# A change to a kernel

A Trainium2 kernel in raw Bass for eight cores. Each change is traced through the code before it is run; then its result is given, and at the end why.

## The inputs

From the reference program:

~~~python
D_MODEL = 1024
BATCH = 8
SEQ = 4096
DEPTH = 4
POOL_WIDTH = D_MODEL // 2
POOL_WINDOWS = (2, 4, 8, 16)
N_POOL_GROUPS = 4
POOL_GROUP = POOL_WIDTH // N_POOL_GROUPS
POOL_MAX_WINDOW = 16
CONV_WIDTH = D_MODEL // 2
CONV_KERNEL = 31
LRU_WIDTH = D_MODEL
LRU_HEADS = 4
LRU_BLOCK = LRU_WIDTH // LRU_HEADS
LRU_CONV = 4
LRU_C = 8.0
N_BRANCHES = 3
IN_WIDTH = 2 * POOL_WIDTH + 3 * CONV_WIDTH + 2 * LRU_WIDTH + N_BRANCHES * D_MODEL
EPS = 1e-6
kernel_name = "hybrid_pool_conv_rglru_gated_trunk"
def setup_inputs(seed: int = 0) -> dict:
    key = jax.random.key(seed)
    ks = jax.random.split(key, 24)
    f32 = jnp.float32
    def nrm(k, shape, fan_in):
        return jax.random.normal(k, shape, f32) * (fan_in ** -0.5)
    def small(k, shape, s=0.01):
        return jax.random.normal(k, shape, f32) * s
    a0 = jax.random.uniform(ks[17], (DEPTH, LRU_WIDTH), f32, 0.9, 0.999)
    sig = a0 ** (1.0 / LRU_C)
    lru_lambda = jnp.log(sig) - jnp.log1p(-sig)
    return {
        "x": jax.random.normal(ks[0], (BATCH, SEQ, D_MODEL), f32),
        "norm_pre": 1.0 + small(ks[1], (DEPTH, D_MODEL), 0.05),
        "w_in": nrm(ks[2], (DEPTH, D_MODEL, IN_WIDTH), D_MODEL),
        "pool_w": nrm(ks[3], (DEPTH, N_POOL_GROUPS, POOL_GROUP, POOL_GROUP), POOL_GROUP),
        "pool_scale": 1.0 + small(ks[4], (DEPTH, POOL_WIDTH), 0.05),
        "w_pool_out": nrm(ks[5], (DEPTH, POOL_WIDTH, D_MODEL), POOL_WIDTH),
        "conv_dw": nrm(ks[6], (DEPTH, CONV_KERNEL, CONV_WIDTH), CONV_KERNEL),
        "conv_b": small(ks[7], (DEPTH, CONV_WIDTH)),
        "conv_ln_g": 1.0 + small(ks[8], (DEPTH, CONV_WIDTH), 0.05),
        "conv_ln_b": small(ks[9], (DEPTH, CONV_WIDTH)),
        "w_conv_out": nrm(ks[10], (DEPTH, CONV_WIDTH, D_MODEL), CONV_WIDTH),
        "lru_conv_w": nrm(ks[11], (DEPTH, LRU_CONV, LRU_WIDTH), LRU_CONV),
        "lru_conv_b": small(ks[12], (DEPTH, LRU_WIDTH)),
        "lru_wa": nrm(ks[13], (DEPTH, LRU_HEADS, LRU_BLOCK, LRU_BLOCK), LRU_BLOCK),
        "lru_ba": small(ks[14], (DEPTH, LRU_WIDTH)),
        "lru_wx": nrm(ks[15], (DEPTH, LRU_HEADS, LRU_BLOCK, LRU_BLOCK), LRU_BLOCK),
        "lru_bx": small(ks[16], (DEPTH, LRU_WIDTH)),
        "lru_lambda": lru_lambda,
        "w_lru_out": nrm(ks[18], (DEPTH, LRU_WIDTH, D_MODEL), LRU_WIDTH),
        "w_out": nrm(ks[19], (DEPTH, D_MODEL, D_MODEL), D_MODEL),
        "norm_post": 1.0 + small(ks[20], (DEPTH, D_MODEL), 0.05),
    }
~~~

## The kernel

This version passes the check below. Parts that the changes do not touch are left out, as marked.

~~~python
import numpy as np
import concourse.bass as bass
import concourse.mybir as mybir
from concourse.bass_utils import run_bass_kernel_spmd
F32 = mybir.dt.float32
F32R = mybir.dt.float32r
BF16 = mybir.dt.bfloat16
AF = mybir.ActivationFunctionType
ALU = mybir.AluOpType
D = 1024
SEQ = 4096
DEPTH = 4
T = 512
NKT = 8
INW = 7680
EPS = 1e-6
NVL = 132
NCONST = 1952
NPH = 4
NG = 16
NSH = 9
HIST = 8
CH = 4096
RING = 5
NSQ = 5
NBF = 6
NCF = 2
NPK = 23
PK_USED = [CH] * 15 + [512, CH, CH, CH, CH, CH, CH, CH]
NSC = 27
SC_USED = PK_USED + [CH] * 4
SETS = {AF.Silu: (1,), AF.Tanh: (1, 2), AF.Exp: (3, 2), AF.Ln: (3,)}
class Op:
    __slots__ = ("eng", "fn", "deps", "order", "sig", "val", "dma_key", "uid", "cost", "lat", "table",
                 "succ", "left", "ready", "due")
    def __init__(self, eng, fn, dma_key=None, uid=0, cost=0.3, lat=0.0, table=()):
        self.eng = eng
        self.fn = fn
# ... lines 39 to 44 left out
        self.cost = cost
        self.lat = lat
        self.table = table
        self.succ = []
        self.left = 0
        self.ready = 0.0
        self.due = 1e18
class Prog:
    ENGS = ("pe", "act", "dve", "pool", "sp")
# ... lines 54 to 59 left out
    def _dep(self, op, prod, raw):
# ... lines 61 to 67 left out
        if prod not in op.deps:
            op.deps.append(prod)
    def add(self, eng, fn, reads=(), writes=(), dma_key=None, cost=0.3, lat=0.0, table=()):
        self.n += 1
        op = Op(eng, fn, dma_key, self.n, cost, lat, table)
        for k in reads:
            b = self.bufs.setdefault(k, {"w": [], "r": []})
            for w in b["w"]:
                self._dep(op, w, True)
        for k in writes:
            b = self.bufs.setdefault(k, {"w": [], "r": []})
            for w in b["w"]:
                self._dep(op, w, False)
            for r in b["r"]:
                self._dep(op, r, False)
        for k in reads:
            self.bufs[k]["r"].append(op)
        for k in writes:
            b = self.bufs[k]
            b["w"] = [op]
            b["r"] = []
        self.all.append(op)
        return op
    def arrange(self):
# ... lines 92 to 107 left out
        wait = {e: [] for e in self.ENGS}
        table = 0
        dma_free = 0.0
        for o in self.all:
            if o.left == 0:
                wait[o.eng].append(o)
        done = 0
        self.span = 0.0
        while done < len(self.all):
            best, at = None, 1e18
            for e in self.ENGS:
                if wait[e]:
                    x = max(free[e], min(o.ready for o in wait[e]))
                    if x < at:
                        best, at = e, x
            assert best is not None, "no order"
            ready = [o for o in wait[best] if o.ready <= at + 1e-9]
            if best == "act":
                o = min(ready, key=lambda o: (o.due + (6.0 if o.table and table not in o.table else 0.0), o.uid))
# ... lines 127 to 143 left out
            for s in o.succ:
                s.ready = max(s.ready, at + cost if s.eng == best == "pe" else end + (0.15 if s.eng != best else 0.07))
                s.left -= 1
                if s.left == 0:
                    wait[s.eng].append(s)
    def emit(self, nc, sems, final_waits):
        for e in self.ENGS:
# ... lines 151 to 158 left out
        engs = {"pe": "tensor", "act": "scalar", "dve": "vector", "pool": "gpsimd", "sp": "sync"}
        def run(ename):
            def body(eng):
                waited = {}
                for op in self.ops[ename]:
                    need = {}
                    for d in op.deps:
                        key = d.dma_key if d.dma_key is not None else d.eng
                        need[key] = max(need.get(key, 0), d.val)
                    for key, val in need.items():
                        if waited.get(key, 0) >= val:
                            continue
                        eng.wait_ge(sems[key], val)
                        waited[key] = val
                    ins = op.fn(eng)
                    if op.dma_key is not None:
                        ins.then_inc(sems[op.dma_key], 16)
                    elif op.sig:
                        ins.then_inc(sems[ename], 1)
                if ename == "sp":
                    for key in final_waits:
                        if key in self.dma_cnt:
                            eng.wait_ge(sems[key], self.dma_cnt[key])
            return body
        with nc.Block() as block:
# ... lines 184 to 186 left out
def build_nc(n_tiles=SEQ // T, depth=DEPTH, debug=False):
    ntok = n_tiles * T
    nc = bass.Bass("TRN2", target_bir_lowering=False, dynamic_dma_scratch_size=1024)
    xT = nc.dram_tensor("xT", [NKT, 128, ntok], F32, kind="ExternalInput").ap()
    wpk = nc.dram_tensor("wpk", [depth, NPK, 128, CH], F32, kind="ExternalInput").ap()
    vecs_d = nc.dram_tensor("vecs", [128, DEPTH * NVL], F32, kind="ExternalInput").ap()
    cst_d = nc.dram_tensor("cst", [128, NCONST], F32, kind="ExternalInput").ap()
    oT = nc.dram_tensor("oT", [NKT, 128, ntok], F32, kind="ExternalOutput").ap()
    wsc = nc.dram_tensor("wsc", [depth, NSC, 128, CH], BF16, kind="Internal").ap()
    xsc = nc.dram_tensor("xsc", [NKT, 128, ntok], F32, kind="Internal").ap()
    P = Prog()
    import contextlib
    es = contextlib.ExitStack()
    with es:
        def sb(name, shape, dt):
            return es.enter_context(nc.sbuf_tensor(name, shape, dt))
        X = sb("X", [128, 2, NKT, T], F32)
        H = sb("H", [128, 2, NKT, T], BF16)
        UP = sb("UP", [128, 4, T], BF16)
        UC = sb("UC", [128, 4, T], BF16)
        UL = sb("UL", [128, 8, T], BF16)
        MB = sb("MB", [128, 8, T], BF16)
        M = sb("M", [128, 8, T], F32)
        RSTD = sb("RSTD", [128, 2, T], F32)
        PTOKS = sb("PTOKS", [128, T], BF16)
        HST = sb("HST", [128, 8], F32)
        C = sb("C", [128, 4, NPH, 128], BF16)
        CP = sb("CP", [128, NG, HIST + 128], BF16)
        SIL = MB[:, 0:4, :].rearrange("p f (g n) -> p f g n", g=4)
        M8 = sb("M8", [128, NG, NPH, 32], BF16)
        TAP = sb("TAP", [128, NG * NSH * NPH], BF16)
        EB = sb("EB", [128, 32], BF16)
        BONES = sb("BONES", [128, 128], F32R)
        R = sb("R", [128, 8, T + 4], BF16)
        FP = sb("FP", [128, 12, T], F32)
        FS = sb("FS", [128, 2, T], F32)
        PT = sb("PT", [128, 4, T], BF16)
        BP = sb("BP", [128, NBF, T], BF16)
        RNG = sb("RNG", [128, RING, CH], BF16)
        VEC = sb("VEC", [128, DEPTH * NVL], F32)
        DV = sb("DV", [128, DEPTH * 40], F32)
        TMPV = sb("TMPV", [128, 4 * 32], F32)
        ONES = sb("ONES", [128, 128], F32R)
        EPSD = sb("EPSD", [128, 4], F32)
        SQ = sb("SQ", [128, NSQ, T], F32R)
        LNA = sb("LNA", [128, 4, T], F32R)
        CF = sb("CF", [128, NCF, T], F32)
        BAND = sb("BAND", [128, 12, 128], BF16)
        PS = es.enter_context(nc.psum_tensor("PS", [128, 8, T], F32))
        dma_keys = (["xi0", "xi1", "xo0", "xo1", "vec", "cst", "cst1", "cst3", "tap", "cn", "pw"] + [f"xf{i}" for i in range(NKT)] + [f"xl{i}" for i in range(NKT)] + [f"cp{i}" for i in range(4)] + [f"wb{i}" for i in range(RING)]
                    + [f"ring{i}" for i in range(RING)] + [f"rc{i}" for i in range(RING)] + [f"wc{i}" for i in range(4)])
        sems = {k: es.enter_context(nc.semaphore(k)) for k in ["pe", "act", "dve", "pool", "sp"] + dma_keys}
        rot = {"b": 0, "p": 0, "c": 0, "q": 0, "wc": 0}
        def turn(kind, n):
            i = rot[kind] % n
            rot[kind] += 1
            return i
        def btile():
            i = turn("b", NBF)
            return BP[:, i, :], f"BP{i}"
        def qtile():
            i = turn("q", NSQ)
            return SQ[:, i, :], f"SQ{i}"
        def pbank():
            i = turn("p", 7)
            return PS[:, i, :], f"PS{i}"
        def mm(out, lhsT, rhs, start, stop, reads, writes, n=512):
            return P.add("pe", lambda e: e.matmul(out, lhsT, rhs, start=start, stop=stop), reads, writes,
                         cost=0.0025 + n * 0.00042, lat=0.2)
        def act(out, in_, func, reads, writes, bias=None, scale=None, n=512):
            kw = {}
            if bias is not None:
                kw["bias"] = bias
            if scale is not None:
                kw["scale"] = scale
            return P.add("act", lambda e: e.activation(out, in_, func, **kw), reads, writes,
                         cost=0.06 + n * 0.00086, lat=0.2, table=SETS.get(func, ()))
        def vcost(eng, n):
            return 0.1 + n * 0.0011 if eng == "dve" else 0.2 + n * 0.0021
        def tt(eng, out, in0, in1, op, reads, writes, n=512):
            return P.add(eng, lambda e: e.tensor_tensor(out, in0, in1, op), reads, writes, cost=vcost(eng, n), lat=0.1)
        def ts(eng, out, in0, s1, op0, reads, writes, s2=None, op1=None, n=512):
            if op1 is None:
                return P.add(eng, lambda e: e.tensor_scalar(out, in0, s1, None, op0), reads, writes, cost=vcost(eng, n), lat=0.1)
            return P.add(eng, lambda e: e.tensor_scalar(out, in0, s1, s2, op0, op1), reads, writes, cost=vcost(eng, n), lat=0.1)
        def stt(out, in0, scalar, in1, op0, op1, reads, writes, n=512):
            return P.add("dve", lambda e: e.scalar_tensor_tensor(out, in0, scalar, in1, op0, op1), reads, writes,
                         cost=vcost("dve", n), lat=0.1)
        def cp(eng, out, in_, reads, writes, n=512):
            return P.add(eng, lambda e: e.tensor_copy(out, in_), reads, writes, cost=vcost(eng, n), lat=0.1)
        def dma(out, in_, key, reads, writes, eng="sp", mb=1.0):
            return P.add(eng, lambda e: e.dma_start(out=out, in_=in_), reads, writes, dma_key=key,
                         cost=1.0 if eng == "pool" else 0.1, lat=3.5 * mb)
        dma(VEC[:], vecs_d[:, :], "vec", [], ["VEC"], mb=0.4)
        dma(BAND[:].rearrange("p a b -> p (a b)"), cst_d[:, 256:1792], "cst1", [], ["BAND"], eng="pool", mb=0.5)
        dma(EB[:], cst_d[:, 1792:1824], "cst3", [], ["EB"], eng="pool", mb=0.1)
        P.add("dve", lambda e: e.memset(FS[:, 0, 0:128], 1.0), [], ["FS0"], cost=0.2)
        cp("dve", ONES[:], FS[:, 0, 0:128], ["FS0"], ["ONES"], n=128)
        P.add("dve", lambda e: e.memset(FS[:, 1, 0:128], 0.0), [], ["FS1"])
        for q in range(NPH):
            P.add("dve", lambda e, q=q: e.memset(FS[q * 32:(q + 1) * 32, 1, q * 32:(q + 1) * 32], 1.0), [], ["FS1"])
        cp("dve", BONES[:], FS[:, 1, 0:128], ["FS1"], ["BONES"], n=128)
        P.add("pool", lambda e: e.memset(EPSD[:, 0:1], float(D * EPS)), [], ["EPSD"])
# ... lines 290 to 292 left out
        EPSH = sb("EPSH", [128, 1], F32)
# ... lines 294 to 314 left out
        def taps(l):
            dma(TAP[:], wpk[l, 15, :, 512:512 + NG * NSH * NPH], "tap", [], ["TAP"], eng="pool", mb=0.3)
        def last_shift(l):
            tt("dve", M8[:].rearrange("p g q f -> p (g q) f"), EB[:].unsqueeze(1).broadcast_to([128, 64, 32]),
               TAP[:, 512:576].unsqueeze(2).broadcast_to([128, 64, 32]), ALU.mult, ["EB", "TAP"], ["M8"], n=2048)
        nslot = [0]
        def next_chunk(l, t, c):
# ... lines 322 to 343 left out
            return RNG[:, s, :], key
        def fold(l):
            wt, wtk = RNG[:, nslot[0] % RING, :], f"RNG{nslot[0] % RING}"
            dma(wt, wpk[l, 0], f"rc{nslot[0] % RING}", [], [wtk], eng="pool", mb=2)
            nslot[0] += 1
            s = nslot[0] % RING
            out, ok = RNG[:, s, :], f"RNG{s}"
            nslot[0] += 1
            pw, pwk = btile()
            dma(pw, wpk[l, 15, :, 0:512], "pw", [], [pwk], eng="pool", mb=0.3)
            for kt in range(NKT):
                ps, pk = pbank()
                for g in range(4):
                    mm(ps[:, g * 128:(g + 1) * 128], wt[:, g * 1024 + kt * 128:g * 1024 + (kt + 1) * 128], pw[:, g * 128:(g + 1) * 128],
                       True, True, [wtk, pwk], [pk], n=128)
                act(out[:, kt * 512:(kt + 1) * 512], ps, AF.Copy, [pk], [ok])
            dma(wsc[l, 0], out, f"wb{s}", [ok], [f"WSC{l}_0"])
            return out, ok
        def cast_weights(l, c, when):
            used = SC_USED[c]
            q = turn("wc", 4)
            dma(wsc[l, c, :, 0:used], wpk[l, c, :, 0:used], f"wc{q}", [when], [f"WSC{l}_{c}", f"WCQ{q}"], eng="pool",
                mb=3 * used / 4096.0)
        SUMB = (PS[:, 7, :], "PS7")
        class NormSum:
            def __init__(self):
                self.n = 0
                self.tiles = []
                self.ready = []
            def add(self, src, reads):
                a, k = qtile()
                act(a, src, AF.Square, reads, [k])
                self.tiles.append((a, k))
                self.n += 1
                if self.n % 2 == 0:
                    self.join(self.n // 2 - 1, 2)
                if self.n % 4 == 0:
                    self.ready.append(self.tiles.pop())
            def join(self, i, n):
                (a, ak), (b, bk) = self.tiles[-2:]
                tt("pool", b, a.bitcast(F32), b.bitcast(F32), ALU.add, [ak, bk], [bk])
                self.tiles.pop(-2)
                if self.n % 4 == 0:
                    (a, ak), (b, bk) = self.tiles[-2:]
                    tt("pool", b, a.bitcast(F32), b.bitcast(F32), ALU.add, [ak, bk], [bk])
                    self.tiles.pop(-2)
            def step(self, i):
                a, k = self.ready[i]
                mm(SUMB[0], ONES[:], a, i == 0, i == NKT // 4 - 1, ["ONES", k], [SUMB[1]])
        def colsum(tiles, ones, onek):
            ps, pk = pbank()
            for i, (a, k) in enumerate(tiles):
                mm(ps, ones[:], a, i == 0, i == len(tiles) - 1, [onek, k], [pk])
            return ps, pk
        def rsqrt_of(out, ok, ps, pk, eps):
            act(out, ps, AF.Ln, [pk, "EPSD"], [ok], bias=eps)
            act(out, out, AF.Exp, [ok], [ok], scale=-0.5)
        def proj(w, wk, ncol, src, srck, nk=NKT):
            ps, pk = pbank()
            for kt in range(nk):
                mm(ps, w[:, kt, ncol:ncol + 128], src[:, kt, :], kt == 0, kt == nk - 1, [srck(kt), wk], [pk])
            return ps, pk
        class Tile:
            def __init__(self, l, t):
# ... lines 408 to 413 left out
                self.Hs = H[:, self.par]
            def vcol(self, off, i=0):
                return VEC[:, self.vb + off + i:self.vb + off + i + 1]
            def dcol(self, off, i=0):
                return DV[:, self.db + off + i:self.db + off + i + 1]
            def xk(self, i):
                return f"X{self.par}_{i}"
            def hk(self, i):
                return f"H{self.par}_{i}"
            def chunk(self, c, nk=NKT):
                w, wk = next_chunk(self.l, self.t, c)
                return w[:, 0:nk * (SC_USED[c] // nk)].rearrange("p (k f) -> p k f", k=nk), wk
            def hproj(self, w, wk, ncol):
                return proj(w, wk, ncol, self.Hs, self.hk)
            def load(self):
                src = xT if self.l == 0 else xsc
                if self.l == self.t == 0:
                    for k in range(NKT):
                        dma(self.Xs[:, k, :], src[k, :, self.tok], f"xf{k}", [], [self.xk(k)], mb=0.25)
                    return
                dma(self.Xs, src[:, :, self.tok].rearrange("k p t -> p k t"), f"xi{self.par}",
                    [f"XD{self.t}"], [self.xk(k) for k in range(NKT)], mb=2)
            def front(self):
                ns = NormSum()
                for kt in range(NKT):
                    ns.add(self.Xs[:, kt, :], [self.xk(kt)])
                yield
                ns.step(0)
                yield
                ns.step(1)
                ps, pk = SUMB
                rs = RSTD[:, 0, :]
                rsqrt_of(rs, "RS0", ps, pk, EPSD[:, 0:1])
                for kt in range(NKT):
                    stt(self.Hs[:, kt, :], self.Xs[:, kt, :], self.dcol(0, kt), rs, ALU.mult, ALU.mult,
                        [self.xk(kt), f"DVh{self.l}", "RS0"], [self.hk(kt)])
            def glu(self):
                allcp = [f"CP{p}_{g}" for p in range(4) for g in range(4)]
                if self.t == 0:
                    P.add("pool", lambda e: e.memset(CP[:, :, 0:HIST], 0.0), [], allcp)
                else:
                    cp("pool", CP[:, :, 0:HIST], CP[:, :, 128:128 + HIST], allcp, allcp, n=NG * HIST)
                w2, k2 = self.chunk(2)
                w3, k3 = self.chunk(3)
                for ft in range(4):
                    psv, pkv = self.hproj(w2, k2, ft * 128)
                    psg, pkg = self.hproj(w3, k3, ft * 128)
                    f, fk = FS[:, ft % 2, :], f"FS{ft % 2}"
                    f3 = f.rearrange("p (q n) -> p q n", q=NPH)
                    act(f3, psg.rearrange("p (n q) -> p q n", q=NPH), AF.Tanh, [pkg], [fk], scale=0.5)
                    stt(C[:, ft], f3, 1.0, psv.rearrange("p (n q) -> p q n", q=NPH), ALU.add, ALU.mult, [pkv, fk], [f"C{ft}"])
                for g4 in range(4):
                    for p in range(NPH):
                        dma(CP[p * 32:(p + 1) * 32, g4:NG:4, HIST:HIST + 128], C[g4 * 32:(g4 + 1) * 32, :, p, :], f"cp{g4}",
                            [f"C{f}" for f in range(4)], [f"CP{p}_{g4}"], mb=0.03)
            def rval(self):
                if self.t == 0:
                    P.add("pool", lambda e: e.memset(R[:, :, 0:3], 0.0), [], [f"R{f}" for f in range(8)])
                    P.add("pool", lambda e: e.memset(HST[:], 0.0), [], [f"HST{f}" for f in range(8)])
                else:
                    cp("pool", R[:, :, 0:3], R[:, :, T:T + 3], [f"R{f}" for f in range(8)], [f"R{f}" for f in range(8)], n=24)
                for half in range(2):
                    w, wk = self.chunk(5 + half)
                    for f4 in range(4):
                        ft = half * 4 + f4
                        ps, pk = self.hproj(w, wk, f4 * 128)
                        act(R[:, ft, 3:3 + T], ps, AF.Copy, [pk], [f"R{ft}"])
                        yield
            def pval(self):
                w, wk = fold(0) if self.l == self.t == 0 else next_chunk(self.l, self.t, 0)
                w = w.rearrange("p (k f) -> p k f", k=NKT)
                if self.t > 0:
                    cp("pool", PTOKS[:], PT[:, 3, :], ["PT3"], ["PTOKS"])
                for t4 in range(4):
                    ps, pk = pbank()
                    for kt in range(NKT):
                        mm(ps, self.Hs[:, kt, t4 * 128:(t4 + 1) * 128], w[:, kt, :], kt == 0, kt == NKT - 1,
                           [self.hk(kt), wk], [pk])
                    act(PT[:, t4, :], ps, AF.Copy, [pk], [f"PT{t4}"])
            def gate(self, c, dst, name, base=0):
                w, wk = self.chunk(c)
                for f in range(4):
                    ps, pk = self.hproj(w, wk, f * 128)
                    act(dst[:, base + f, :], ps, AF.Silu, [pk], [f"{name}{base + f}"])
# ... lines 498 to 509 left out
            def conv(self, ft):
                w, wk0 = next_chunk(self.l, self.t, 23 + ft)
                ps, pk = pbank()
                for g4 in range(4):
                    g = ft * 4 + g4
                    for m in range(NSH):
                        wm, wk = (w[:, (g4 * 8 + m) * 128:(g4 * 8 + m + 1) * 128], wk0) if m < 8 else (
                            M8[:, g].rearrange("p q f -> p (q f)"), "M8")
                        mm(ps[:, g4 * 128:(g4 + 1) * 128], wm, CP[:, g, HIST - m:HIST - m + 128], m == 0, m == NSH - 1,
                           [f"CP{p}_{g4}" for p in range(4)] + [wk], [pk], n=128)
                cb = VEC[:, self.vb + 20 + ft * 4:self.vb + 24 + ft * 4].unsqueeze(2).broadcast_to([128, 4, 128])
                tt("dve", LNA[:, ft, :].rearrange("p (g n) -> p g n", g=4), ps.rearrange("p (g n) -> p g n", g=4), cb, ALU.add,
                   [pk, "VEC"], [f"LNA{ft}"])
            def lnorm(self):
                csq = []
                for ft in range(4):
                    a2, a2k = qtile()
                    act(a2, LNA[:, ft, :].bitcast(F32), AF.Square, [f"LNA{ft}"], [a2k])
                    csq.append((a2, a2k))
                psm, pkm = colsum([(LNA[:, ft, :], f"LNA{ft}") for ft in range(4)], BONES, "BONES")
                pss, pks = colsum(csq, BONES, "BONES")
                s1, s2 = FS[:, 0, 256:384], FS[:, 1, 256:384]
                for ps, pk, i, s in ((psm, pkm, 0, s1), (pss, pks, 1, s2)):
                    act(FS[:, i, 0:256], ps[:, 0:256], AF.Copy, [pk], [f"FS{i}"], n=256)
                    tt("dve", FS[:, i, 0:256], FS[:, i, 0:256], ps[:, 256:512], ALU.add, [pk, f"FS{i}"], [f"FS{i}"], n=256)
                    tt("dve", s, FS[:, i, 0:128], FS[:, i, 128:256], ALU.add, [f"FS{i}"], [f"FS{i}"], n=128)
                q = FS[:, 1, 384:512]
                tt("dve", q, s1, s1, ALU.mult, ["FS0"], ["FS1"], n=128)
                stt(s2, s2, 512.0, q, ALU.mult, ALU.subtract, ["FS1"], ["FS1"], n=128)
                act(s2, s2, AF.Ln, ["FS1", "EPSD"], ["FS1"], bias=EPSD[:, 1:2], scale=1.0 / (512.0 * 512.0), n=128)
                act(s2, s2, AF.Exp, ["FS1"], ["FS1"], scale=-0.5, n=128)
                for ft in range(4):
                    x = LNA[:, ft, :].bitcast(F32).rearrange("p (g n) -> p g n", g=4)
                    a, ak = M[:, 4 + ft, :].rearrange("p (g n) -> p g n", g=4), f"M{4 + ft}"
                    stt(a, s1.unsqueeze(1).broadcast_to([128, 4, 128]), -1.0 / 512.0, x, ALU.mult, ALU.add,
                        [f"LNA{ft}", "FS0"], [ak])
                    tt("dve", a, a, s2.unsqueeze(1).broadcast_to([128, 4, 128]), ALU.mult, [ak, "FS1"], [ak])
                    for g4 in range(4):
                        g = ft * 4 + g4
                        act(SIL[:, ft, g4, :], a[:, g4, :], AF.Silu, [ak, "VEC"] + ([f"MB{ft}"] if g4 else []),
                            [f"SIL{g}"] + ([] if g4 else [f"MB{ft}"]), bias=self.vcol(52, g), scale=self.vcol(36, g), n=128)
                for g4 in range(4):
                    for q in range(NPH):
                        dma(C[g4 * 32:(g4 + 1) * 32, :, q, :], SIL[q * 32:(q + 1) * 32, :, g4, :], "cn",
                            [f"SIL{f * 4 + g4}" for f in range(4)] + [f"MB{f}" for f in range(4)], [f"CN{q}_{g4}"], mb=0.03)
                for ft in range(4):
                    tt("pool", UC[:, ft, :].rearrange("p (n q) -> p n q", q=NPH), C[:, ft].rearrange("p q n -> p n q"),
                       UC[:, ft, :].rearrange("p (n q) -> p n q", q=NPH), ALU.mult,
                       [f"CN{q}_{g4}" for q in range(4) for g4 in range(4)] + [f"C{ft}", f"UC{ft}"], [f"UC{ft}"])
            def lfp(self, hd, k):
                i = (hd % 2) * 6 + k
                return FP[:, i, :], f"FP{i}"
            def lru_weights(self):
                wax, self.waxk = next_chunk(self.l, self.t, 16)
                self.wav = wax[:, 0:2048].rearrange("p (h k f) -> p h k f", h=4, k=2)
                self.wxv = wax[:, 2048:4096].rearrange("p (h k f) -> p h k f", h=4, k=2)
            def lru_conv(self, hd):
                xcb = []
                for f2 in range(2):
                    ft = hd * 2 + f2
                    a, ak = self.lfp(hd, f2)
                    for k in range(4):
                        wk = self.vcol(100 + ft * 4 + k)
                        if k == 0:
                            ts("dve", a, R[:, ft, 0:T], wk, ALU.mult, [f"R{ft}", "VEC"], [ak], s2=self.vcol(68, ft), op1=ALU.add)
                        else:
                            stt(a, R[:, ft, k:k + T], wk, a, ALU.mult, ALU.add, [f"R{ft}", "VEC", ak], [ak])
                    b, bk = btile()
                    act(b, a, AF.Copy, [ak], [bk])
                    xcb.append((b, bk))
                self.xcb[hd] = xcb
            def lru_gates(self, hd):
                xcb = self.xcb[hd]
                for f2 in range(2):
                    ft = hd * 2 + f2
                    psr, pkr = pbank()
                    for k2 in range(2):
                        mm(psr, self.wav[:, hd, k2, f2 * 128:(f2 + 1) * 128], xcb[k2][0], k2 == 0, k2 == 1,
                           [xcb[k2][1], self.waxk], [pkr])
                    psi, pki = pbank()
                    for k2 in range(2):
                        mm(psi, self.wxv[:, hd, k2, f2 * 128:(f2 + 1) * 128], xcb[k2][0], k2 == 0, k2 == 1,
                           [xcb[k2][1], self.waxk], [pki])
                    rg, rgk = self.lfp(hd, 2 + f2)
                    ig, igk = self.lfp(hd, 4 + f2)
                    act(rg, psr, AF.Tanh, [pkr, f"DVl{self.l}"], [rgk], bias=self.dcol(24, ft), scale=0.5)
                    act(ig, psi, AF.Tanh, [pki, f"DVl{self.l}"], [igk], bias=self.dcol(32, ft), scale=0.5)
            def lru_scan(self, hd):
                for f2 in range(2):
                    ft = hd * 2 + f2
                    xc, xck = self.lfp(hd, f2)
                    av, avk = self.lfp(hd, 2 + f2)
                    ig, igk = self.lfp(hd, 4 + f2)
                    act(av, av, AF.Exp, [avk, f"DVl{self.l}"], [avk], scale=self.dcol(16, ft), bias=self.dcol(16, ft))
                    stt(xc, ig, 1.0, xc, ALU.add, ALU.mult, [igk, xck], [xck])
                    stt(ig, av, float(1.0 - 2.0 ** -24), av, ALU.min, ALU.mult, [avk], [igk])
                    act(ig, ig, AF.Ln, [igk, "EPSD"], [igk], bias=EPSD[:, 2:3], scale=-1.0)
                    act(ig, ig, AF.Exp, [igk, "EPSH"], [igk], bias=EPSH[:], scale=0.5)
                    tt("dve", xc, xc, ig, ALU.mult, [xck, igk], [xck])
                    P.add("dve", lambda e, av=av, xc=xc, ig=ig, ini=HST[:, ft:ft + 1]: e.tensor_tensor_scan(
                        ig, av, xc, ini, ALU.mult, ALU.add), [avk, xck, f"HST{ft}"], [igk], cost=1.3, lat=0.1)
                    cp("pool", HST[:, ft:ft + 1], ig[:, T - 1:T], [igk], [f"HST{ft}"], n=1)
                    tt("pool", UL[:, ft, :], ig, UL[:, ft, :], ALU.mult, [igk, f"UL{ft}"], [f"UL{ft}"])
            def merge(self, bi):
                wy, wg, U, nk, uname = [(17, (9, 10), UP, 4, "UP"), (18, (11, 12), UC, 4, "UC"),
                                        ((19, 20), (13, 14), UL, 8, "UL")][bi]
                for half in range(2):
                    g, gk = self.chunk(wg[half])
                    if bi < 2 and half == 0:
                        y, yk = self.chunk(wy, nk)
                    if bi == 2:
                        y, yk = self.chunk(wy[half], nk)
                    for j4 in range(4):
                        j = half * 4 + j4
                        psg, pkg = self.hproj(g, gk, j4 * 128)
                        psy, pky = proj(y, yk, j4 * 128 if bi == 2 else j * 128, U, lambda kt: f"{uname}{kt}", nk)
                        ci = turn("c", NCF)
                        f, fk = CF[:, ci, :], f"CF{ci}"
                        act(f, psg, AF.Tanh, [pkg], [fk], scale=0.5)
                        if bi == 0:
                            stt(M[:, j, :], f, 1.0, psy, ALU.add, ALU.mult, [pky, fk], [f"M{j}"])
                        else:
                            stt(f, f, 1.0, psy, ALU.add, ALU.mult, [pky, fk], [fk])
                            if bi == 1:
                                tt("pool", M[:, j, :], M[:, j, :], f, ALU.add, [f"M{j}", fk], [f"M{j}"])
                            else:
                                tt("pool", MB[:, j, :], M[:, j, :], f, ALU.add, [f"M{j}", fk], [f"MB{j}"])
                        yield
            def wout(self):
                ns = NormSum()
                for half in range(2):
                    w, wk = self.chunk(21 + half)
                    for j4 in range(4):
                        j = half * 4 + j4
                        ps, pk = proj(w, wk, j4 * 128, MB, lambda kt: f"MB{kt}")
                        act(M[:, j, :], ps, AF.Copy, [pk], [f"M{j}"])
                        ns.add(ps, [pk])
                        if j == 7:
                            ns.step(0)
                yield
                yield
                yield
                ns.step(1)
                rs = RSTD[:, 1, :]
                rsqrt_of(rs, "RS1", SUMB[0], SUMB[1], EPSD[:, 3:4])
                for j in range(NKT):
                    stt(M[:, j, :], M[:, j, :], self.dcol(8, j), rs, ALU.mult, ALU.mult, [f"M{j}", f"DVp{self.l}", "RS1"], [f"M{j}"])
                    tt("dve" if j % 2 == 0 else "pool", self.Xs[:, j, :], self.Xs[:, j, :], M[:, j, :], ALU.add,
                       [self.xk(j), f"M{j}"], [self.xk(j)])
                dst = oT if self.l == depth - 1 else xsc
                if self is seq[-1]:
                    for j in range(NKT):
                        dma(dst[j, :, self.tok], self.Xs[:, j, :], f"xl{j}", [self.xk(j)], [f"XL{j}"], mb=0.25)
                    return
                dma(dst[:, :, self.tok].rearrange("k p t -> p k t"), self.Xs, f"xo{self.par}",
                    [self.xk(k) for k in range(NKT)], [f"XD{self.t}"], mb=2)
        def run(steps):
            for _ in steps:
                pass
        seq = [Tile(l, t) for l in range(depth) for t in range(n_tiles)]
# ... lines 670 to 673 left out
        for n, cur in enumerate(seq):
            nxt = seq[n + 1] if n + 1 < len(seq) else None
            casts = []
            if cur.l + 1 < depth:
                casts = [c for c in range(1, NPK) if c != 15 and (2 + c % (n_tiles - 2) if cur.l == 0 else c % n_tiles) == cur.t]
            def some_casts(n, when):
                for c in casts[:n]:
                    cast_weights(cur.l + 1, c, when)
                del casts[:n]
            some_casts(1, cur.hk(0))
            if cur.t == min(1, n_tiles - 1) and cur.l + 1 < depth:
                taps(cur.l + 1)
            if cur.t == 0:
                last_shift(cur.l)
            if n:
                cur.glu()
            if cur.t == min(6, n_tiles - 1) and cur.l + 1 < depth:
                fold(cur.l + 1)
            tail = seq[n - 1].wout() if n else iter(())
            next(tail, None)
            for _ in cur.rval():
                next(tail, None)
            run(tail)
            if not n:
                cur.glu()
            cur.lru_conv(0)
            cur.lru_conv(1)
            if n:
                cur.conv(0)
            cur.pval()
            if not n:
                cur.conv(0)
            some_casts(1, "R7")
            cur.conv(1)
            cur.gate(7, UL, "UL", 0)
            cur.lru_weights()
            cur.lru_gates(0)
            cur.lru_scan(0)
            cur.gate(1, UP, "UP")
            cur.lru_gates(1)
            cur.lru_scan(1)
            cur.lru_conv(2)
            cur.lru_conv(3)
            cur.conv(2)
            cur.band()
            cur.gate(4, UC, "UC")
            cur.conv(3)
            cur.gate(8, UL, "UL", 4)
            some_casts(9, "C3")
            cur.lnorm()
            cur.lru_weights()
            cur.lru_gates(2)
            cur.lru_scan(2)
            if nxt is not None:
                nxt.load()
            for j, _ in enumerate(cur.merge(0)):
                if j == 3:
                    cur.lru_gates(3)
                    cur.lru_scan(3)
            fr = nxt.front() if nxt is not None else iter(())
            next(fr, None)
            for j, _ in enumerate(cur.merge(1)):
                if j >= 6:
                    next(fr, None)
            for j, _ in enumerate(cur.merge(2)):
                if j == 3:
                    run(fr)
        run(seq[-1].wout())
        P.arrange()
        P.emit(nc, sems, dma_keys)
    return nc
def _band_consts():
    cst = np.zeros((128, NCONST), np.float32)
    cst[:, 0:128] = np.eye(128, dtype=np.float32)
    cst[:, 128:256] = 1.0
# ... lines 749 to 760 left out
    cst[:, 1792:1824] = 0.5 * np.tile(np.eye(32, dtype=np.float32), (4, 1))
    cst[:, 1824:1952] = np.kron(np.eye(4), np.ones((32, 32)))
    return cst
def _pack(inputs, depth):
# ... lines 765 to 768 left out
    def kmaj(w):
        K, N = w.shape
# ... lines 771 to 773 left out
    for l in range(depth):
# ... lines 775 to 792 left out
        for off, name in ((20, "conv_b"), (36, "conv_ln_g"), (52, "conv_ln_b")):
            vecs[:, vb + off:vb + off + NG] = np.tile(f(name)[l].reshape(NG, 32).T, (NPH, 1))
# ... lines 795 to 801 left out
        tap = np.zeros((NPH, 32, NG, NSH * NPH), np.float32)
        for p in range(NPH):
            tap[p, :, :, p:p + 31] = lag
        tap = tap.reshape(128, NG, NSH * NPH)
        wpk[l, 15, :, 512:1024] = tap[:, :, 0:32].reshape(128, 512)
        wpk[l, 15, :, 1024:1088] = tap[:, :, 32:36].reshape(128, 64)
    return wpk, vecs
def run(inputs, n_tiles=SEQ // T, depth=DEPTH, n_cores=8, trace=False, debug=False):
    x = np.asarray(inputs["x"], dtype=np.float32)
    ntok = n_tiles * T
    wpk, vecs = _pack(inputs, depth)
    cst = _band_consts()
    nc = build_nc(n_tiles, depth, debug)
    in_maps = []
    for b in range(n_cores):
        xT = np.ascontiguousarray(x[b, :ntok, :].T).reshape(NKT, 128, ntok)
        in_maps.append({"xT": xT, "wpk": wpk, "vecs": vecs, "cst": cst})
    res = run_bass_kernel_spmd(nc, in_maps, core_ids=list(range(n_cores)), trace=trace)
    out = np.stack([r["oT"].reshape(D, ntok).T for r in res.results], axis=0)
    return out, res
def kernel(**inputs):
    out, _ = run(inputs)
    return np.ascontiguousarray(out.astype(np.float32))
~~~

## The check

Each version is built for the chip and then run in the instruction-level simulator with its race detector on. The run must end, and the outputs must be finite and agree with the reference within bounds. A version can fail by a data race, a semaphore race, a deadlock, NaN or inf, wrong values, a read of memory that it has not written, or a refusal by the build. The simulator fills memory that was never written with NaN and refuses most reads of bytes that still belong to an earlier tile.

## Change 1, to the kernel above

~~~diff
--- before.py
+++ after.py
@@ -193,6 +193,7 @@
     cst_d = nc.dram_tensor("cst", [128, NCONST], F32, kind="ExternalInput").ap()
     oT = nc.dram_tensor("oT", [NKT, 128, ntok], F32, kind="ExternalOutput").ap()
     wsc = nc.dram_tensor("wsc", [depth, NSC, 128, CH], BF16, kind="Internal").ap()
+    csc = nc.dram_tensor("csc", [2, 128, 4 * T], BF16, kind="Internal").ap()
     xsc = nc.dram_tensor("xsc", [NKT, 128, ntok], F32, kind="Internal").ap()
     P = Prog()
     import contextlib
@@ -233,7 +234,7 @@
         CF = sb("CF", [128, NCF, T], F32)
         BAND = sb("BAND", [128, 12, 128], BF16)
         PS = es.enter_context(nc.psum_tensor("PS", [128, 8, T], F32))
-        dma_keys = (["xi0", "xi1", "xo0", "xo1", "vec", "cst", "cst1", "cst3", "tap", "cn", "pw"] + [f"xf{i}" for i in range(NKT)] + [f"xl{i}" for i in range(NKT)] + [f"cp{i}" for i in range(4)] + [f"wb{i}" for i in range(RING)]
+        dma_keys = (["xi0", "xi1", "xo0", "xo1", "vec", "cst", "cst1", "cst3", "tap", "pw", "ci", "co"] + [f"cn{i}" for i in range(4)] + [f"xf{i}" for i in range(NKT)] + [f"xl{i}" for i in range(NKT)] + [f"cp{i}" for i in range(4)] + [f"wb{i}" for i in range(RING)]
                     + [f"ring{i}" for i in range(RING)] + [f"rc{i}" for i in range(RING)] + [f"wc{i}" for i in range(4)])
         sems = {k: es.enter_context(nc.semaphore(k)) for k in ["pe", "act", "dve", "pool", "sp"] + dma_keys}
         rot = {"b": 0, "p": 0, "c": 0, "q": 0, "wc": 0}
@@ -259,24 +260,27 @@
                 kw["bias"] = bias
             if scale is not None:
                 kw["scale"] = scale
+            ptrs = int(bias is not None and not isinstance(bias, float)) + int(scale is not None and not isinstance(scale, float))
             return P.add("act", lambda e: e.activation(out, in_, func, **kw), reads, writes,
-                         cost=0.06 + n * 0.00086, lat=0.2, table=SETS.get(func, ()))
-        def vcost(eng, n):
-            return 0.1 + n * 0.0011 if eng == "dve" else 0.2 + n * 0.0021
+                         cost=0.08 + n * 0.00086 + 0.1 * ptrs, lat=0.2, table=SETS.get(func, ()))
+        def vcost(eng, n, reads):
+            if eng == "pool":
+                return 0.2 + n * 0.0025
+            return 0.1 + n * (0.00115 if any(r.startswith("PS") for r in reads) else 0.0014)
         def tt(eng, out, in0, in1, op, reads, writes, n=512):
-            return P.add(eng, lambda e: e.tensor_tensor(out, in0, in1, op), reads, writes, cost=vcost(eng, n), lat=0.1)
+            return P.add(eng, lambda e: e.tensor_tensor(out, in0, in1, op), reads, writes, cost=vcost(eng, n, reads), lat=0.1)
         def ts(eng, out, in0, s1, op0, reads, writes, s2=None, op1=None, n=512):
             if op1 is None:
-                return P.add(eng, lambda e: e.tensor_scalar(out, in0, s1, None, op0), reads, writes, cost=vcost(eng, n), lat=0.1)
-            return P.add(eng, lambda e: e.tensor_scalar(out, in0, s1, s2, op0, op1), reads, writes, cost=vcost(eng, n), lat=0.1)
+                return P.add(eng, lambda e: e.tensor_scalar(out, in0, s1, None, op0), reads, writes, cost=vcost(eng, n, reads), lat=0.1)
+            return P.add(eng, lambda e: e.tensor_scalar(out, in0, s1, s2, op0, op1), reads, writes, cost=vcost(eng, n, reads), lat=0.1)
         def stt(out, in0, scalar, in1, op0, op1, reads, writes, n=512):
             return P.add("dve", lambda e: e.scalar_tensor_tensor(out, in0, scalar, in1, op0, op1), reads, writes,
-                         cost=vcost("dve", n), lat=0.1)
+                         cost=vcost("dve", n, reads), lat=0.1)
         def cp(eng, out, in_, reads, writes, n=512):
-            return P.add(eng, lambda e: e.tensor_copy(out, in_), reads, writes, cost=vcost(eng, n), lat=0.1)
+            return P.add(eng, lambda e: e.tensor_copy(out, in_), reads, writes, cost=vcost(eng, n, reads), lat=0.1)
         def dma(out, in_, key, reads, writes, eng="sp", mb=1.0):
             return P.add(eng, lambda e: e.dma_start(out=out, in_=in_), reads, writes, dma_key=key,
-                         cost=1.0 if eng == "pool" else 0.1, lat=3.5 * mb)
+                         cost=1.0 if eng == "pool" else 0.5 if mb > 0.05 else 0.71, lat=3.0 * mb)
         dma(VEC[:], vecs_d[:, :], "vec", [], ["VEC"], mb=0.4)
         dma(BAND[:].rearrange("p a b -> p (a b)"), cst_d[:, 256:1792], "cst1", [], ["BAND"], eng="pool", mb=0.5)
         dma(EB[:], cst_d[:, 1792:1824], "cst3", [], ["EB"], eng="pool", mb=0.1)
@@ -367,29 +371,15 @@
         SUMB = (PS[:, 7, :], "PS7")
         class NormSum:
             def __init__(self):
-                self.n = 0
                 self.tiles = []
-                self.ready = []
             def add(self, src, reads):
                 a, k = qtile()
                 act(a, src, AF.Square, reads, [k])
                 self.tiles.append((a, k))
-                self.n += 1
-                if self.n % 2 == 0:
-                    self.join(self.n // 2 - 1, 2)
-                if self.n % 4 == 0:
-                    self.ready.append(self.tiles.pop())
-            def join(self, i, n):
-                (a, ak), (b, bk) = self.tiles[-2:]
-                tt("pool", b, a.bitcast(F32), b.bitcast(F32), ALU.add, [ak, bk], [bk])
-                self.tiles.pop(-2)
-                if self.n % 4 == 0:
-                    (a, ak), (b, bk) = self.tiles[-2:]
-                    tt("pool", b, a.bitcast(F32), b.bitcast(F32), ALU.add, [ak, bk], [bk])
-                    self.tiles.pop(-2)
             def step(self, i):
-                a, k = self.ready[i]
-                mm(SUMB[0], ONES[:], a, i == 0, i == NKT // 4 - 1, ["ONES", k], [SUMB[1]])
+                for k in range(4 * i, 4 * i + 4):
+                    a, key = self.tiles[k]
+                    mm(SUMB[0], ONES[:], a, k == 0, k == NKT - 1, ["ONES", key], [SUMB[1]])
         def colsum(tiles, ones, onek):
             ps, pk = pbank()
             for i, (a, k) in enumerate(tiles):
@@ -435,12 +425,11 @@
                     [f"XD{self.t}"], [self.xk(k) for k in range(NKT)], mb=2)
             def front(self):
                 ns = NormSum()
-                for kt in range(NKT):
-                    ns.add(self.Xs[:, kt, :], [self.xk(kt)])
-                yield
-                ns.step(0)
-                yield
-                ns.step(1)
+                for h in range(2):
+                    for kt in range(4 * h, 4 * h + 4):
+                        ns.add(self.Xs[:, kt, :], [self.xk(kt)])
+                    yield
+                    ns.step(h)
                 ps, pk = SUMB
                 rs = RSTD[:, 0, :]
                 rsqrt_of(rs, "RS0", ps, pk, EPSD[:, 0:1])
@@ -462,23 +451,24 @@
                     f3 = f.rearrange("p (q n) -> p q n", q=NPH)
                     act(f3, psg.rearrange("p (n q) -> p q n", q=NPH), AF.Tanh, [pkg], [fk], scale=0.5)
                     stt(C[:, ft], f3, 1.0, psv.rearrange("p (n q) -> p q n", q=NPH), ALU.add, ALU.mult, [pkv, fk], [f"C{ft}"])
-                for g4 in range(4):
-                    for p in range(NPH):
-                        dma(CP[p * 32:(p + 1) * 32, g4:NG:4, HIST:HIST + 128], C[g4 * 32:(g4 + 1) * 32, :, p, :], f"cp{g4}",
-                            [f"C{f}" for f in range(4)], [f"CP{p}_{g4}"], mb=0.03)
-            def rval(self):
+                dma(csc[0].rearrange("p (f q n) -> p f q n", f=4, q=NPH), C[:], "ci", [f"C{f}" for f in range(4)], ["CSC0"], mb=0.5)
+                rows = csc[0].rearrange("(g c) (f q n) -> q c f g n", g=4, f=4, q=NPH)
+                for p in range(NPH):
+                    for f in range(4):
+                        dma(CP[p * 32:(p + 1) * 32, f * 4:(f + 1) * 4, HIST:HIST + 128], rows[p, :, f], f"cp{p}", ["CSC0"],
+                            [f"CP{p}_{f}"], mb=0.1)
+            def rval_start(self):
                 if self.t == 0:
                     P.add("pool", lambda e: e.memset(R[:, :, 0:3], 0.0), [], [f"R{f}" for f in range(8)])
                     P.add("pool", lambda e: e.memset(HST[:], 0.0), [], [f"HST{f}" for f in range(8)])
                 else:
                     cp("pool", R[:, :, 0:3], R[:, :, T:T + 3], [f"R{f}" for f in range(8)], [f"R{f}" for f in range(8)], n=24)
-                for half in range(2):
-                    w, wk = self.chunk(5 + half)
-                    for f4 in range(4):
-                        ft = half * 4 + f4
-                        ps, pk = self.hproj(w, wk, f4 * 128)
-                        act(R[:, ft, 3:3 + T], ps, AF.Copy, [pk], [f"R{ft}"])
-                        yield
+            def rval(self, half):
+                w, wk = self.chunk(5 + half)
+                for f4 in range(4):
+                    ft = half * 4 + f4
+                    ps, pk = self.hproj(w, wk, f4 * 128)
+                    act(R[:, ft, 3:3 + T], ps, AF.Copy, [pk], [f"R{ft}"])
             def pval(self):
                 w, wk = fold(0) if self.l == self.t == 0 else next_chunk(self.l, self.t, 0)
                 w = w.rearrange("p (k f) -> p k f", k=NKT)
@@ -516,7 +506,7 @@
                         wm, wk = (w[:, (g4 * 8 + m) * 128:(g4 * 8 + m + 1) * 128], wk0) if m < 8 else (
                             M8[:, g].rearrange("p q f -> p (q f)"), "M8")
                         mm(ps[:, g4 * 128:(g4 + 1) * 128], wm, CP[:, g, HIST - m:HIST - m + 128], m == 0, m == NSH - 1,
-                           [f"CP{p}_{g4}" for p in range(4)] + [wk], [pk], n=128)
+                           [f"CP{p}_{ft}" for p in range(4)] + [wk], [pk], n=128)
                 cb = VEC[:, self.vb + 20 + ft * 4:self.vb + 24 + ft * 4].unsqueeze(2).broadcast_to([128, 4, 128])
                 tt("dve", LNA[:, ft, :].rearrange("p (g n) -> p g n", g=4), ps.rearrange("p (g n) -> p g n", g=4), cb, ALU.add,
                    [pk, "VEC"], [f"LNA{ft}"])
@@ -548,14 +538,15 @@
                         g = ft * 4 + g4
                         act(SIL[:, ft, g4, :], a[:, g4, :], AF.Silu, [ak, "VEC"] + ([f"MB{ft}"] if g4 else []),
                             [f"SIL{g}"] + ([] if g4 else [f"MB{ft}"]), bias=self.vcol(52, g), scale=self.vcol(36, g), n=128)
+                dma(csc[1].rearrange("p (f g n) -> p f g n", f=4, g=4), SIL, "co",
+                    [f"SIL{g}" for g in range(NG)] + [f"MB{f}" for f in range(4)], ["CSC1"], mb=0.5)
+                rows = csc[1].rearrange("(q c) (f g n) -> g c f q n", q=NPH, f=4, g=4)
                 for g4 in range(4):
-                    for q in range(NPH):
-                        dma(C[g4 * 32:(g4 + 1) * 32, :, q, :], SIL[q * 32:(q + 1) * 32, :, g4, :], "cn",
-                            [f"SIL{f * 4 + g4}" for f in range(4)] + [f"MB{f}" for f in range(4)], [f"CN{q}_{g4}"], mb=0.03)
+                    dma(C[g4 * 32:(g4 + 1) * 32], rows[g4], f"cn{g4}", ["CSC1"], [f"CN{g4}"], mb=0.2)
                 for ft in range(4):
-                    tt("pool", UC[:, ft, :].rearrange("p (n q) -> p n q", q=NPH), C[:, ft].rearrange("p q n -> p n q"),
+                    tt("dve", UC[:, ft, :].rearrange("p (n q) -> p n q", q=NPH), C[:, ft].rearrange("p q n -> p n q"),
                        UC[:, ft, :].rearrange("p (n q) -> p n q", q=NPH), ALU.mult,
-                       [f"CN{q}_{g4}" for q in range(4) for g4 in range(4)] + [f"C{ft}", f"UC{ft}"], [f"UC{ft}"])
+                       [f"CN{g4}" for g4 in range(4)] + [f"C{ft}", f"UC{ft}"], [f"UC{ft}"])
             def lfp(self, hd, k):
                 i = (hd % 2) * 6 + k
                 return FP[:, i, :], f"FP{i}"
@@ -571,7 +562,8 @@
                     for k in range(4):
                         wk = self.vcol(100 + ft * 4 + k)
                         if k == 0:
-                            ts("dve", a, R[:, ft, 0:T], wk, ALU.mult, [f"R{ft}", "VEC"], [ak], s2=self.vcol(68, ft), op1=ALU.add)
+                            stt(a, R[:, ft, 0:T], wk, self.vcol(68, ft).broadcast_to([128, T]), ALU.mult, ALU.add,
+                                [f"R{ft}", "VEC"], [ak])
                         else:
                             stt(a, R[:, ft, k:k + T], wk, a, ALU.mult, ALU.add, [f"R{ft}", "VEC", ak], [ak])
                     b, bk = btile()
@@ -607,7 +599,7 @@
                     act(ig, ig, AF.Exp, [igk, "EPSH"], [igk], bias=EPSH[:], scale=0.5)
                     tt("dve", xc, xc, ig, ALU.mult, [xck, igk], [xck])
                     P.add("dve", lambda e, av=av, xc=xc, ig=ig, ini=HST[:, ft:ft + 1]: e.tensor_tensor_scan(
-                        ig, av, xc, ini, ALU.mult, ALU.add), [avk, xck, f"HST{ft}"], [igk], cost=1.3, lat=0.1)
+                        ig, av, xc, ini, ALU.mult, ALU.add), [avk, xck, f"HST{ft}"], [igk], cost=1.5, lat=0.1)
                     cp("pool", HST[:, ft:ft + 1], ig[:, T - 1:T], [igk], [f"HST{ft}"], n=1)
                     tt("pool", UL[:, ft, :], ig, UL[:, ft, :], ALU.mult, [igk, f"UL{ft}"], [f"UL{ft}"])
             def merge(self, bi):
@@ -643,11 +635,9 @@
                         j = half * 4 + j4
                         ps, pk = proj(w, wk, j4 * 128, MB, lambda kt: f"MB{kt}")
                         act(M[:, j, :], ps, AF.Copy, [pk], [f"M{j}"])
+                        if j == 4:
+                            ns.step(0)
                         ns.add(ps, [pk])
-                        if j == 7:
-                            ns.step(0)
-                yield
-                yield
                 yield
                 ns.step(1)
                 rs = RSTD[:, 1, :]
@@ -685,58 +675,52 @@
                 taps(cur.l + 1)
             if cur.t == 0:
                 last_shift(cur.l)
-            if n:
-                cur.glu()
-            if cur.t == min(6, n_tiles - 1) and cur.l + 1 < depth:
-                fold(cur.l + 1)
-            tail = seq[n - 1].wout() if n else iter(())
-            next(tail, None)
-            for _ in cur.rval():
-                next(tail, None)
-            run(tail)
-            if not n:
-                cur.glu()
+            cur.rval_start()
+            cur.rval(0)
             cur.lru_conv(0)
             cur.lru_conv(1)
-            if n:
-                cur.conv(0)
-            cur.pval()
-            if not n:
-                cur.conv(0)
-            some_casts(1, "R7")
-            cur.conv(1)
+            cur.glu()
+            cur.rval(1)
             cur.gate(7, UL, "UL", 0)
             cur.lru_weights()
             cur.lru_gates(0)
             cur.lru_scan(0)
+            cur.lru_conv(2)
+            tail = seq[n - 1].wout() if n else iter(())
+            next(tail, None)
+            cur.lru_gates(1)
+            run(tail)
+            cur.lru_scan(1)
+            cur.lru_conv(3)
+            cur.conv(0)
+            cur.pval()
+            some_casts(1, "R7")
+            cur.conv(1)
+            if cur.t == min(6, n_tiles - 1) and cur.l + 1 < depth:
+                fold(cur.l + 1)
+            cur.conv(2)
             cur.gate(1, UP, "UP")
-            cur.lru_gates(1)
-            cur.lru_scan(1)
-            cur.lru_conv(2)
-            cur.lru_conv(3)
-            cur.conv(2)
+            cur.conv(3)
+            cur.gate(4, UC, "UC")
+            cur.lnorm()
             cur.band()
-            cur.gate(4, UC, "UC")
-            cur.conv(3)
             cur.gate(8, UL, "UL", 4)
-            some_casts(9, "C3")
-            cur.lnorm()
+            some_casts(9, "LNA3")
             cur.lru_weights()
             cur.lru_gates(2)
             cur.lru_scan(2)
+            cur.lru_gates(3)
+            cur.lru_scan(3)
             if nxt is not None:
                 nxt.load()
-            for j, _ in enumerate(cur.merge(0)):
-                if j == 3:
-                    cur.lru_gates(3)
-                    cur.lru_scan(3)
+            run(cur.merge(0))
             fr = nxt.front() if nxt is not None else iter(())
             next(fr, None)
             for j, _ in enumerate(cur.merge(1)):
-                if j >= 6:
+                if j == 6:
                     next(fr, None)
             for j, _ in enumerate(cur.merge(2)):
-                if j == 3:
+                if j == 1:
                     run(fr)
         run(seq[-1].wout())
         P.arrange()
~~~

### Trace

1. The diff, hunk by hunk.
- `csc`: DRAM [2, 128, 2048] bf16.
- `dma_keys`: "cn" becomes cn0..cn3; "ci" and "co" are added; cp0..cp3 stay.
- `act`, `vcost`, `tt`, `ts`, `stt`, `cp`, `dma`: cost and latency numbers only, which feed the schedule.
- `NormSum`: the gpsimd joins go; eight matmuls into PS7 replace two. SQ has 5 slots.
- `front`: two halves of four squares each.
- `glu`: C goes to `csc[0]` under "ci", then 16 DMAs into CP under `cp{p}`, keys `CP{p}_{f}`.
- `rval` splits into `rval_start` and `rval(half)`.
- `conv`: reads `CP{p}_{ft}` instead of `CP{p}_{g4}`.
- `lnorm`: SIL to `csc[1]` under "co", four DMAs into C; the UC product moves to the vector engine.
- `lru_conv`: first tap becomes an `stt` with a broadcast bias; the scan cost changes.
- `wout`: `step(0)` at j == 4, one yield.
- Main loop: stages reordered.

2. SQ slots. In `front`, the first `next(fr)` adds four squares, say SQ0..3. The second runs `ns.step(0)`, whose matmuls read SQ0..3, and only then adds SQ4,0,1,2. In `wout`, at j = 4, tiles 0..3 are in; `ns.step(0)` precedes `ns.add`, so the fifth square takes the spare slot and j = 5..7 reuse slots whose readers are recorded. Between the yield and `run(tail)` only `lru_gates(1)` is traced, which takes no qtile. At most four squares are live; `writes` against the recorded `r` list closes this.

3. PS7. `start` is `k == 0` and `stop` is `k == NKT - 1`, over indices 0..3 then 4..7. All eight write key "PS7", so the order is kept. Can a second group open there in between? `run(fr)` ends in `merge(2)` before the next trip begins `wout`, and `pbank` rotates over banks 0..6. PS7 holds one group at a time.

4. Shapes of the first round trip. `csc[0]` is [128, (f q n)] = 4*4*128 = 2048. `rows[p, :, f]` is [c=32, g=4, n=128]; the destination `CP[p*32:(p+1)*32, f*4:(f+1)*4, HIST:HIST+128]` is [32, 4, 128]. Group f*4+g takes C's partitions g*32+c at feature tile f, the same placement the removed `g4:NG:4` DMA made. `conv(ft)` reads groups ft*4..ft*4+3, matching `CP{p}_{ft}`. The values are right once landed.

5. The second round trip. `rows[g4]` is [32, f, q, n], the destination [32, 4, 4, 128]. The source has four dims on the DRAM side; the Trainium skill does not say a limit for this, so nothing is claimed. The DMAs write C under CN keys, without a C key. Could they overtake the "ci" read of C? They need CSC1, so SIL, LNA, `conv`, CP, CSC0, and so "ci" landed. The next `glu` write of C waits on the UC product, which reads all four CN keys. That chain orders it.

6. Semaphores "ci", "co", cn0..cn3: one DMA each per tile. The next "ci" rewrites CSC0 and waits on all sixteen CP DMAs reading it. No two increments of one such key are in flight together, if its value is a running count per key (the assignment is in the left-out part of `emit` or `arrange`).

7. Semaphores cp0..cp3. The loop is `for p ... for f ... dma(CP[...], rows[p, :, f], f"cp{p}", ["CSC0"], [f"CP{p}_{f}"])`. For p = 0 in the first tile: four DMAs on cp0, for f = 0,1,2,3, raise it to 16, 32, 48, 64. They depend on the same CSC0 and on the halo write of CP, not on each other, so all four can be in flight.
The readers: `conv(0)` reads `CP{p}_0` for p = 0..3, so its need is cp0 >= 16, cp1 >= 16 and so on. `conv(1)` needs 32, `conv(3)` needs 64. `eng.wait_ge(sems[key], val)` waits for exactly the producer's `d.val`.
Question: can cp0 reach 16 without f = 0 landed? Yes. The Trainium skill states that DMA completion is not FIFO per issuing engine, and that two DMAs in flight on one semaphore let a later one's early increments fill the count; it asks for one semaphore per in-flight slot. In a middle tile, tile 3, the wait is 16*13 while increments for 14, 15 and 16 may arrive.

8. Did the earlier version have this? There cp{g4} carried four DMAs for p = 0..3, and each reader listed `CP{p}_{g4}` for every p, so the maximum was always the fourth count: a full drain. The change swaps which index names the semaphore (p) and which the reader selects (ft), so the wait became partial. Does another wait drain it first? Between `glu` and `conv(0)` no PE instruction reads CP; the halo copy of the next tile drains it, but after the convs. Within `conv(0)` all 36 matmuls have the same need. If `arrange` put another conv first, the first one needs the full count only where its own f was issued last on all four keys; the DMAs have equal cost and equal dependencies, and f = 0 is added first. `_dep` is partly left out, but it works on recorded producers, and the four DMAs write different keys.

9. `lru_conv`: the stt takes R in bf16, a pointer scalar and a broadcast [128, T] of VEC, all from partition 0; VEC was loaded under "VEC", which is read. Legal as printed.

10. Reordering of BP and FP. `lru_conv(0)`, `(1)`, `(2)` take BP slots 0..5; `lru_gates(1)` reads 2,3, still intact; `lru_conv(3)` takes 0,1 after gates(0). `lru_conv(2)` overwrites FP0,1 after `lru_scan(0)`. On the t == 6 trip `fold` takes one more slot before `lru_gates(2)`; `band` is left out, so its btile use cannot be counted. `self.wav` is read in gates(1) two ring slots after its fetch, inside RING = 5, with `next_chunk` left out.

11. Other moves. `some_casts(9, "LNA3")` names an existing key written by `conv(3)`. M and MB of the previous tile are consumed by `run(tail)` before `lnorm` writes them. HST and R memsets at t == 0 follow the previous tile's readers by key.

12. Weighing. Step 7 needs no special schedule: the first `conv(0)` waits for 16 on a semaphore that four unordered DMAs increment by 16. The wait is ambiguous before any stale value matters, and a stale CP read is the consequence of it. The race detector is forecast to report a semaphore race on cp0..cp3 first; a data race on CP is the second possibility, and the unseen `band` slot count a distant third.

Verdict before the run: it fails with a semaphore race (chance of passing: 9 in 100).

### Result

The version failed with a semaphore race.

~~~text
SemaphoreRace: PE (I-274) waits for semaphore $137 cp0 >= 16, which can be met by SP (I-59048) (incremented it to 16) and also by SP (I-59060) (incremented it to 64): on hardware the wait may pass after either.
~~~

## Trying a fix

Step 7 found this fault: PE's wait for cp0 >= 16 is `conv(0)` taking the count of f = 0 alone, while SP I-59048 lifts cp0 to 16 and I-59060 to 64. Naming the semaphore by `f` makes each reader's four keys its semaphore's whole batch.

~~~diff
--- before.py
+++ after.py
@@ -456,5 +456,5 @@
                 for p in range(NPH):
                     for f in range(4):
-                        dma(CP[p * 32:(p + 1) * 32, f * 4:(f + 1) * 4, HIST:HIST + 128], rows[p, :, f], f"cp{p}", ["CSC0"],
+                        dma(CP[p * 32:(p + 1) * 32, f * 4:(f + 1) * 4, HIST:HIST + 128], rows[p, :, f], f"cp{f}", ["CSC0"],
                             [f"CP{p}_{f}"], mb=0.1)
             def rval_start(self):
~~~

`conv(ft)` lists `CP{p}_{ft}` for all four p, so its largest count on `cp{ft}` is 64 per tile, a full drain in any issue order. The next tile's batch follows the halo copy, which waits for all sixteen. No semaphore or buffer is added. The main remaining risk is a fault hidden so far: `fold` now takes a BP slot between `lru_conv(3)` and `lru_gates(2)`, and `band` is left out. Chance of passing: 82 in 100.

The patched version passed the check.

The patched version passed, so the race is gone in the simulator; no chip ran it. It cures the fault and adds no order: `conv(ft)` already needs all four p and still waits only for its own `f`. It gives up nothing; no other printed place needs this repair. The forecast's "halo copy" is a memset at `t == 0`; it takes the same keys. `band`'s BP use was left-out code, only flagged.

## Why change 1 failed

The Trainium skill's DMA page decides this: completion is not FIFO per issuing engine, and two in-flight DMAs sharing a semaphore let a later one's early increments fill the count. Before the change, each reader listed every DMA of its semaphore's batch, so it waited for the total. A chip could be harmed too: by that page's rule the wait can pass with CP partly stale. No chip run is shown.

The trace in hindsight. The forecast was right. Step 7 decided it, and step 8 correctly finds the protection before the change. Recounted, their counts hold: 16 to 64 in the first tile, 16*13 at tile 3. Steps 6, 8 and 10 lean partly on left-out lines (`emit` or `arrange`, `_dep`, `band`, `next_chunk`) and say so. The patched version's pass bears out, in the simulator, step 5's four-dim source, step 9's operands and step 10's slot use, since those lines are unchanged there. The data race named second stems from the same shared semaphore; the patched version shows none.

To carry over. When a change regroups DMAs that share a semaphore, or the keys their readers list, check that each reader's wait still counts every DMA on that semaphore that is ordered neither after the wait nor after the completion of the DMAs that the wait counts.
